# A change to a kernel

A Trainium2 kernel in raw Bass. Each change is traced through the code before it is run; then its result is given, and at the end why.

## The inputs

From the reference program:

~~~python
D_MODEL = 1024
BATCH = 1
SEQ = 512
DEPTH = 1
CHUNK = 64
EPS = 1e-6
NEG_INF = -1e30
CONV_CH = 512
CONV_K = 31
N_Q_HEADS = 8
N_KV_HEADS = 2
HEAD_DIM = 64
Q_GROUP = N_Q_HEADS // N_KV_HEADS
ATTN_WIDTH = N_Q_HEADS * HEAD_DIM
KV_WIDTH = N_KV_HEADS * HEAD_DIM
WINDOW = 128
WINDOW_CHUNKS = WINDOW // CHUNK
BAND = WINDOW_CHUNKS * CHUNK
N_BRANCH = 2
OFF_CONV = 0
OFF_Q = OFF_CONV + 2 * CONV_CH
OFF_K = OFF_Q + ATTN_WIDTH
OFF_V = OFF_K + KV_WIDTH
OFF_GATE = OFF_V + KV_WIDTH
IN_COLS = OFF_GATE + N_BRANCH * D_MODEL
PEER_HEADS = 8
PEER_NKEYS = 128
PEER_N = PEER_NKEYS * PEER_NKEYS
PEER_QDIM = 256
PEER_HALF = PEER_QDIM // 2
PEER_TOPK = 16
PEER_BLOCK = 128
N_MOD = 6
kernel_name = "hybrid_conv_swa_peer_block"
_drawn_inputs = setup_inputs
def setup_inputs(seed: int = 0) -> dict:
    key = jax.random.key(seed)
    ks = jax.random.split(key, 24)
    f32 = jnp.float32
    nrm = lambda k, shape, sc: jax.random.normal(k, shape, f32) * sc
    return {
        "x": nrm(ks[0], (BATCH, SEQ, D_MODEL), 1.0),
        "c": nrm(ks[1], (BATCH, D_MODEL), 1.0),
        "w_ada": nrm(ks[2], (DEPTH, D_MODEL, N_MOD * D_MODEL), D_MODEL ** -0.5),
        "b_ada": nrm(ks[3], (DEPTH, N_MOD * D_MODEL), 0.02),
        "g_norm1": 1.0 + nrm(ks[4], (DEPTH, D_MODEL), 0.02),
        "w_in": nrm(ks[5], (DEPTH, D_MODEL, IN_COLS), D_MODEL ** -0.5),
        "w_dw": nrm(ks[6], (DEPTH, CONV_K, CONV_CH), CONV_K ** -0.5),
        "b_dw": nrm(ks[7], (DEPTH, CONV_CH), 0.02),
        "ln_g": 1.0 + nrm(ks[8], (DEPTH, CONV_CH), 0.02),
        "ln_b": nrm(ks[9], (DEPTH, CONV_CH), 0.02),
        "w_conv_out": nrm(ks[10], (DEPTH, CONV_CH, D_MODEL), CONV_CH ** -0.5),
        "w_attn_out": nrm(ks[11], (DEPTH, ATTN_WIDTH, D_MODEL), ATTN_WIDTH ** -0.5),
        "attn_sinks": nrm(ks[12], (DEPTH, N_Q_HEADS), 0.5),
        "w_out": nrm(ks[13], (DEPTH, D_MODEL, D_MODEL), D_MODEL ** -0.5),
        "g_norm2": 1.0 + nrm(ks[14], (DEPTH, D_MODEL), 0.02),
        "w_pq": nrm(ks[15], (DEPTH, D_MODEL, PEER_HEADS * PEER_QDIM), D_MODEL ** -0.5),
        "sub_keys": nrm(ks[16], (DEPTH, PEER_HEADS, 2, PEER_NKEYS, PEER_HALF), PEER_HALF ** -0.5),
        "peer_u": nrm(ks[17], (DEPTH, PEER_N, D_MODEL), D_MODEL ** -0.5),
        "peer_v": nrm(ks[18], (DEPTH, PEER_N, D_MODEL), PEER_TOPK ** -0.5),
        "g_final": 1.0 + nrm(ks[19], (D_MODEL,), 0.02),
    }
def setup_inputs(seed=0):
    import zlib
    import numpy as np
    out = dict(_drawn_inputs(seed))
    spreads = {}
    factors = {'b_ada': 2.745,
     'g_norm1': 5.462,
     'b_dw': 6.081,
     'ln_g': 27.589,
     'ln_b': 27.118,
     'attn_sinks': 8.0,
     'g_norm2': 16.569,
     'g_final': 7.839}
    for name, (base, spread) in spreads.items():
        noise = np.random.default_rng([zlib.crc32(name.encode()), seed]).standard_normal(out[name].shape)
        drawn = base * np.exp(spread * noise) if base else spread * noise
        out[name] = jnp.asarray(drawn.astype(out[name].dtype))
    for name, factor in factors.items():
        out[name] = (out[name] * factor).astype(out[name].dtype)
    return out
~~~

## The kernel

This version passes the check below. Parts that the changes do not touch are left out, as marked.

~~~python
import math
import numpy as np
import concourse.bass as bass
from concourse import mybir
from contextlib import ExitStack
P = 128
D = 1024
T = 512
KT = D // P
TB = T // P
CT = 4
TAPS = 31
# ... lines 13 to 16 left out
PH = 8
NK = 128
TOPK = 16
SLOTS = PH * TOPK
# ... lines 21 to 24 left out
DB = TB - 1
DT = DB * P
XT = NK
HT = 32
PIECES = DT // HT
# ... lines 30 to 38 stand in the diff
TURNS = XT // BODY
P_CONV, P_QKV, P_GATE, P_PROJ, P_WOUT, P_PQ, STREAM = 0, 4, 7, 15, 19, 23, 31
FRONT = 2 * P_PROJ
HIS = 3
AHEAD = 2
MODS = 6
CHUNKS = MODS * KT
# ... lines 46 to 54 left out
N_PQ = N_RMS2 + 1
N_LIST = N_PQ + 2 * PH
BANKS = 4
def build(nc, stream, wada, skT, xT, cols, rows, biasd, identd, puT, pu, pv, gmat, hsave, out):
# ... lines 59 to 61 left out
    with ExitStack() as ctx:
        def sb(name, shape, dt=f32):
            return ctx.enter_context(nc.sbuf_tensor(name, shape, dt))
        def sem(name):
            return ctx.enter_context(nc.semaphore(name))
        place = ExitStack()
        place.enter_context(nc.sbuf_tensor("under_mid", [P, 16 * D], f32))
# ... lines 69 to 72 left out
        place.enter_context(nc.sbuf_tensor("under_alo", [P, 4 * D], f32))
# ... lines 74 to 78 left out
        wring = big[:, 0:8 * D].rearrange("p (s j k c) -> p s j k c", s=4, j=2, k=KT)
        hT = big[:, 8 * D:12 * D].rearrange("p (k t) -> p k t", k=KT)
        nT = big[:, 12 * D:16 * D].rearrange("p (k t) -> p k t", k=KT)
        mid = big[:, 16 * D:22 * D]
        low = sb("low", [P, 4 * D])
        skw = low[:, 2 * D:4 * D].rearrange("p (h n) -> p h n", n=NK)
# ... lines 85 to 89 left out
        ones = sb("ones", [P, P])
# ... lines 91 to 166 left out
        Q = mid[:, :]
        qh = Q[:, 0:4 * T].rearrange("p (e s t) -> p e s t", e=2, s=2)
# ... lines 169 to 183 left out
        diag = sq[:, :, :].rearrange("p a (q c) -> p (a q) c", c=P)
# ... lines 185 to 188 left out
        piece = big[:, 2 * D:10 * D].rearrange("p (a i t) -> p a i t", a=PRING, i=NK)
        ohj = low[:, 0:2 * D].rearrange("p (s j) -> p s j", j=NK)
        ohi = low[:, 2 * D:4 * D].rearrange("p (s j) -> p s j", j=NK)
        lists = att[:, 0:3 * DT].rearrange("p (q t) -> p q t", q=3)
        ugap = [big[:, q * D:(q + 1) * D] for q in GPLACE]
        aside = att[:, 1216:1216 + (GAP - KEPT) * DT].rearrange("p (n t) -> p n t", n=GAP - KEPT)
# ... lines 195 to 198 left out
        yout = row
        graw = att[:, 0:8 * DT].rearrange("p (s h a t) -> p s h a t", s=2, h=PIECES, a=4)
        gel = att[:, 8 * DT:10 * DT].rearrange("p (s t) -> p s t", s=2)
        ps = ctx.enter_context(nc.psum_tensor("ps", [P, 8, 512], f32))
        PT_B, O_B = ps[:, 6, :], ps[:, 7, :]
        MOD = ps[:, 7, 0:MODS * KT]
        MOD2 = ps[:, 3, KEYS:KEYS + MODS * KT]
        MOD3 = ps[:, 7, 0:MODS * KT]
        def w_count(p):
            return 16 * (p // 4 + 1)
        small_here = sem("small_here")
        x_here = sem("x_here")
        skw_here = sem("skw_here")
        ident_here = sem("ident_here")
        late_here = sem("late_here")
        vt_ready, vtok_done, vtok_ready = sem("vt_ready"), sem("vtok_done"), sem("vtok_ready")
# ... lines 215 to 224 left out
        tile_done = sem("tile_done")
        bank_free = [sem(f"bank_free{b}") for b in range(BANKS)]
        mod_done = sem("mod_done")
        mod_ready = sem("mod_ready")
# ... lines 229 to 245 left out
        sc_done, sc_ready, sc_free = sem("sc_done"), sem("sc_ready"), sem("sc_free")
# ... lines 247 to 251 left out
        oh_ready, oh_used, g_taken = sem("oh_ready"), sem("oh_used"), sem("g_taken")
        piece_out = [sem(f"piece_out{k}") for k in range(PRING)]
        side_done, side_free = sem("side_done"), sem("side_free")
        h_saved, h_here = [sem(f"h_saved{e}") for e in range(2)], sem("h_here")
        u_here, v_here, g_here = ([sem(f"{w}_here{e}") for e in range(2)] for w in "uvg")
        ugap_here = [sem(f"ugap_here{q}") for q in range(8)]
        early_moved, ulo_early = sem("early_moved"), sem("ulo_early")
        uhi_ready, ulo_ready, vhi_ready, vlo_ready = (sem(f"{w}_ready") for w in ("uhi", "ulo", "vhi", "vlo"))
        u_done, v_done = sem("u_done"), sem("v_done")
        gel_ready, a_ready, ahi_ready, alo_ready = (sem(f"{w}_ready") for w in ("gel", "a", "ahi", "alo"))
        idx_ready = sem("idx_ready")
        g_last = sem("g_last")
# ... lines 264 to 270 left out
        def freed(eng, n):
            eng.wait_ge(bank_free[n % BANKS], n // BANKS + 1)
        block = ctx.enter_context(nc.Block())
        @block.sync
        def _(sp):
# ... lines 276 to 290 left out
            sp.dma_start(hT, xT).then_inc(x_here, 16)
# ... lines 292 to 325 left out
            sp.dma_start(skw, skT).then_inc(skw_here, 16)
            for p in range(P_PQ, STREAM):
                load_pair(p)
            def load_u(n, e):
                sp.dma_start(uraw[:, e, :], puT[bass.ds(n, 1), :, :].rearrange("a p f -> (a p) f")
                             ).then_inc(u_here[e], 16)
            for n in range(GAP):
# ... lines 333 to 342 stand in the diff
                    if rest_after(n) == p:
                        sp.wait_ge(ulo_early, n - GAP + 1)
                        load_u(n + 2, n % 2)
                if p % 8 == 7:
                    k = p // 8
                    sp.wait_ge(g_taken, p + 1 + 4)
# ... lines 349 to 363 stand in the diff
                             pv[bass.ds((g * BODY + 2 * e) * P, 2 * P), :].rearrange("(a p) f -> p a f", p=P)
                             ).then_inc(v_here[e % 2], 16)
            def load_g(g, q):
                sp.wait_ge(a_ready, g * BODY + 4 * q + 4)
                sp.dma_start(graw[:, (q + 1) % 2, :, :, :].rearrange("p h a t -> p h (a t)"),
                             gmat[:, :, bass.ds((g * BODY + 4 * q) * HT, 4 * HT)].rearrange("h p f -> p h f")
                             ).then_inc(g_here[(q + 1) % 2], 16)
            def load_turn(g, last=False, first=False):
                i = 0
                for e in range(BODY // 2):
                    if first and e == 2:
                        for k in range(PRING):
                            sp.wait_ge(piece_out[k], 16 * (PIECES // PRING))
# ... lines 377 to 385 left out
            sp.wait_ge(ulo_early, EARLY - GAP + 1)
# ... lines 387 to 399 left out
        def _(pool):
            nc.gpsimd.memset(ones[:, :], 1.0).then_inc(consts, 1)
# ... lines 402 to 410 left out
            nc.gpsimd.sem_inc(sel_free, 1)
            STEPS = 9
            def select_half(h, e, half, done):
                n = [half * 5]
                def pstep(ins):
# ... lines 416 to 418 left out
                    nc.gpsimd.sem_inc(pool_turn, 1)
# ... lines 420 to 436 left out
            with pool.Fori(0, PH // 2 - 1) as h2:
                for e in range(2):
                    select(h2 * 2 + e, e, h2 * (2 * STEPS) + e * STEPS)
            select(PH - 2, 0, (PH - 2) * STEPS)
            def fetch(table, it, r0, first=False):
                for half in range(2):
                    if not first or half:
                        pool.wait_ge(row_used, it * (2 * DOTS) + (r0 + half * DOTS - ROWBUF + 1))
                    nc.gpsimd.tensor_copy(islot[:, half, :], eidx[:, bass.ds(it * (2 * DOTS) + half * DOTS, DOTS)]
                                          ).then_inc(slot_copied, 1)
                    pool.wait_ge(slot_copied, it * 2 + (r0 // DOTS + half + 1))
                    nc.gpsimd.sem_inc(pool_turn, 1)
                    for s in range(DOTS):
                        r = half * DOTS + s
                        if s and not (first and r < ROWBUF):
                            pool.wait_ge(row_used, it * (2 * DOTS) + (r0 + r - ROWBUF + 1))
                            nc.gpsimd.sem_inc(pool_turn, 1)
                        nc.gpsimd.indirect_dma_start(
                            out=row[:, r % ROWBUF, :], out_offset=None, in_=table,
                            in_offset=bass.IndirectOffsetOnAxis(ap=islot[:, half, s:s + 1], axis=0)
                            ).then_inc(row_here[r % ROWBUF], 16)
# ... lines 458 to 464 stand in the diff
            with pool.Fori(0, SLOTS // (2 * DOTS)) as it:
                fetch(pv, it, SLOTS)
        @block.tensor
        def _(pe):
            def bank(n):
                if n >= BANKS:
                    pe.wait_ge(bank_free[n % BANKS], n // BANKS)
                return ps[:, n % BANKS, :]
            def column_sum(o, sq0, k, count):
                pe.wait_ge(sq_ready, sq0 + k + 1)
                mm = nc.tensor.matmul(o, ones[:, :], sq[:, (sq0 + k) % 2, :], start=(k == 0), stop=(k == count - 1))
                mm.then_inc(sq_used if k < count - 1 else tile_done, 1)
            def column_sums(n, sq0, count):
                o = bank(n)
                for k in range(count):
                    column_sum(o, sq0, k, count)
            def eat(i):
                q, k = divmod(i, KT)
                pe.wait_ge(ada_here[SLOT[i]], ada_count(i))
                for c in range(KT):
                    mm = nc.tensor.matmul(MOD[:, q * KT + c:q * KT + c + 1], ada_slot(i)[:, c * P:(c + 1) * P],
                                          cond[:, k:k + 1], start=False, stop=False)
                mm.then_inc(ada_eaten, 1)
            def modulation(q):
                pe.wait_ge(macc_ready, q + 1)
                for c in range(KT):
                    mm = nc.tensor.matmul((MOD if q < 2 else MOD2 if q == 2 else MOD3)[:, q * KT + c:q * KT + c + 1],
                                          macc[q][:, c * P:(c + 1) * P], ones[:, 0:1], start=(q >= 2),
                                          stop=(q >= 2 or (q == 1 and c == KT - 1)))
                return mm
            def product(o, lhs, rhs, count=KT, begins=False, need=None):
                for k in range(count):
                    if need is not None:
                        pe.wait_ge(n_ready, need + k + 1)
                    mm = nc.tensor.matmul(o, lhs(k), rhs(k), start=(k == 0), stop=(k == count - 1))
                    if begins and k == 0:
                        mm.then_inc(pair_begun, 1)
                return mm
            def three(o, j, k, begins=False):
                hi, lo = whi[j % HIS][:, k * P:(k + 1) * P], wlo[:, j // 2 % 4, j % 2, k, :]
                for w, a in ((hi, ahi), (hi, alo), (lo, ahi)):
                    mm = nc.tensor.matmul(o, w, a[:, k, :], start=(k == 0 and w is hi and a is ahi),
                                          stop=(k == KT - 1 and w is lo))
                    if begins and w is hi and a is ahi:
                        mm.then_inc(pair_begun, 1)
                return mm
            def front_tile(o, j):
                pe.wait_ge(wlo_ready, j + 1)
                for k in range(KT):
                    mm = three(o, j, k, begins=(j % 2 == 0 and k == 0))
# ... lines 515 to 517 left out
            nc.tensor.matmul(MOD[:, 0:2 * KT], zeros[:, :], ones[:, 0:2 * KT], start=True, stop=False)
            column_sums(N_RMS1, 0, KT)
            modulation(0)
            for i in DIRECT:
                eat(i)
            modulation(1).then_inc(mod_done, 1)
            pe.wait_ge(wlo_ready, 2)
            pair = [bank(N_CONV), bank(N_CONV + 1)]
            for k in range(KT):
                pe.wait_ge(n1lo_ready, k + 1)
                for j in range(2):
                    mm = three(pair[j], j, k, begins=(j == 0 and k == 0))
                    if k == KT - 1:
                        mm.then_inc(tile_done, 1)
            for j in range(2, 2 * P_GATE):
                mm = front_tile(bank(N_CONV + j), j)
                mm.then_inc(tile_done, 1)
# ... lines 535 to 540 left out
            pe.wait_ge(mod_ready, 1)
# ... lines 542 to 544 left out
            def att_scores(a):
# ... lines 546 to 548 left out
                if a == 3:
                    modulation(2).then_inc(mod_done, 1)
# ... lines 551 to 592 left out
            pe.wait_ge(mod_ready, 2)
            def attn_projection(d):
# ... lines 595 to 602 left out
                mm = product(ps[:, 4 + d % 4, :], lambda k: wring[:, p % 4, d % 2, CT + k, :], lambda k: attnT[:, k, :], CT,
                             begins=(d % 2 == 0))
# ... lines 605 to 609 left out
            mm.then_inc(tile_done, 1)
# ... lines 611 to 615 left out
            for d in range(KT):
# ... lines 617 to 619 left out
                mm = product(bank(N_PROJ + d), lambda k: wring[:, p % 4, d % 2, k, :], lambda k: y[:, k, :], CT,
                             begins=(d % 2 == 0))
                mm.then_inc(tile_done, 1)
            for d in range(KT):
# ... lines 624 to 632 left out
                        if d % 2 == 0 and k == 0 and a is hi and b == 0:
                            mm.then_inc(pair_begun, 1)
                mm.then_inc(tile_done, 1)
            pe.wait_ge(attn_merged, KT)
            modulation(3)
# ... lines 638 to 683 stand in the diff
                if not early:
                    pe.wait_ge(ulo_ready, n - (EARLY - 1))
                else:
                    pe.wait_ge(ulo_early, n - GAP + 1)
                pe.wait_ge(gel_ready, n + 1)
                for k in range(KT):
                    hi, lo = (Us[:, e, w, k * P:(k + 1) * P] for w in range(2))
                    for a, b in ((hi, 0), (hi, 1), (lo, 0)):
                        mm = nc.tensor.matmul(ps[:, 6 + e, 0:DT], a, xs[:, b, k, :],
# ... lines 693 to 699 stand in the diff
            pe.wait_ge(xlo_ready, KT)
            pe.wait_ge(side_free, 2 * TB + 4)
            for n in range(GAP - 1):
                hidden_gap(n)
            pe.wait_ge(list_in, 1)
            for q, src in enumerate((isel, jsel, gw)):
# ... lines 706 to 709 left out
                mm.then_inc(tile_done, 1)
            hidden_gap(GAP - 1)
            for q in range(3):
                freed(pe, N_LIST + q)
            nc.tensor.sem_inc(oh_used, 12)
            for i in range(GROUPS):
                c = i % 4
                pe.wait_ge(oh_ready, i + 1)
                pe.wait_ge(g_taken, i + 1)
                for t in range(4):
                    mm = nc.tensor.matmul(ps[:, c, t * P:(t + 1) * P], ohj[:, 4 * c + t, :], ohi[:, 4 * c + t, :],
                                          start=True, stop=True)
                mm.then_inc(oh_used, 1)
                for n in range(GAP, EARLY):
# ... lines 724 to 744 left out
            pe.wait_ge(g_taken, GROUPS + 4)
# ... lines 746 to 750 left out
        def _(act):
# ... lines 752 to 754 left out
            def squares(src, n0, used, count, need):
                for k in range(count):
# ... lines 757 to 759 left out
                    f(sq[:, (n0 + k) % 2, :], src(k), ACT.Square).then_inc(sq_ready, 1)
            def root(n, count):
                act.wait_ge(tile_done, n + 1)
                f(std, ps[:, n % BANKS, :], ACT.Sqrt, bias=eps[:, 0:1], scale=1.0 / count
                  ).then_inc(bank_free[n % BANKS], 1)
# ... lines 765 to 773 left out
            def w_round(j):
                p = j // 2
                act.wait_ge(w_here[p % 4], w_count(p))
                if HIS <= j < 2 * P_GATE + HIS:
                    act.wait_ge(tile_done, N_CONV + j - HIS + 1)
                elif j >= HIS:
                    act.wait_ge(gate_done, j - HIS - 2 * P_GATE + 1)
                f(whi[j % HIS], wring[:, p % 4, j % 2, :, :].rearrange("p k c -> p (k c)"), ACT.Copy).then_inc(whi_ready, 1)
# ... lines 782 to 788 left out
            act.wait_ge(mod_ready, 1)
# ... lines 790 to 792 left out
            for j in range(2 * P_GATE):
                n = N_CONV + j
                act.wait_ge(tile_done, n + 1)
                if j < 2 * CT:
                    if j % 2:
# ... lines 798 to 800 left out
                        f(sg[:, m % 2, :], ps[:, n % BANKS, :], ACT.Sigmoid).then_inc(bank_free[n % BANKS], 1)
                else:
                    c = j - 2 * CT
                    dst = vT if c == 0 else kT[:, :] if c == 1 else qT[:, c - 2, :]
                    f(dst, ps[:, n % BANKS, :], ACT.Copy, scale=HD ** -0.5 if c >= 2 else 1.0
                      ).then_inc(bank_free[n % BANKS], 1)
                    if c == 0:
                        act.wait_ge(bank_free[n % BANKS], n // BANKS + 1)
                        nc.scalar.sem_inc(vt_ready, 1)
                    if c == 2:
                        act.wait_ge(vtok_done, 1)
                        f(vtok[:, :, :].rearrange("p b d -> p (b d)"), PT_B, ACT.Copy).then_inc(vtok_ready, 1)
                w_round(j + HIS)
            def att_evac(a):
# ... lines 815 to 818 left out
                f(view(ptsb[:, a % 2, :, :].rearrange("p c q -> p (c q)")), view(PT_B), ACT.Copy).then_inc(pt_ready, 1)
# ... lines 820 to 823 left out
            def gate_evac(a):
                act.wait_ge(gate_done, a + 1)
                f(gates[:, a, :], ps[:, 4 + a % 2, :], ACT.Copy).then_inc(gate_taken, 1)
# ... lines 827 to 864 left out
            def wout_round(d):
                p = P_WOUT + d // 2
                act.wait_ge(w_here[p % 4], w_count(p))
                if d >= 2:
                    act.wait_ge(tile_done, N_WOUT + d - 1)
                f(wparts[:, d % 2, 0, :], wring[:, p % 4, d % 2, :, :].rearrange("p k c -> p (k c)"), ACT.Copy
                  ).then_inc(wout_hi, 1)
            for k in range(KT):
# ... lines 873 to 876 left out
                f(mparts[:, 0, k, :], gates[:, k, :], ACT.Copy).then_inc(merged_hi, 1)
            def square(k):
# ... lines 879 to 881 left out
                f(sq[:, k % 2, :], hT[:, k, :], ACT.Square).then_inc(sq_ready, 1)
# ... lines 883 to 888 left out
            act.wait_ge(mod_ready, 4)
            modulate()
            for k in range(KT):
                act.wait_ge(n_ready, k + 1)
                f(xs[:, 0, k, :], nT[:, k, P:T], ACT.Copy).then_inc(xhi_ready, 1)
            for half in range(2):
                act.wait_ge(side_done, half + 1)
                f(g2row[:, half * T:(half + 1) * T], ps[:, 6 + half, :], ACT.Copy).then_inc(side_free, 1)
            nc.scalar.sem_inc(sc_ready, 1)
            nc.scalar.sem_inc(sc_free, 2)
            for e in range(2):
                nc.scalar.sem_inc(h_saved[e], 16)
            def round_u(n, e, g):
                act.wait_ge(u_here[e], g * 16 + 16)
                act.wait_ge(u_done, n + 1)
                f(Us[:, e, 0, :], uraw[:, e, :], ACT.Copy).then_inc(uhi_ready, 1)
            def two_heads(h2, last=False):
                h = h2 * 2
                for e in range(2):
                    for half in range(2):
                        n0 = N_PQ + 2 * e + half
                        act.wait_ge(tile_done, h * 2 + n0 + 1)
                        f(qh[:, e, half, :], ps[:, n0 % BANKS, :], ACT.Copy).then_inc(bank_free[n0 % BANKS], 1)
                    act.wait_ge(sc_done, h + e + 1)
                    act.wait_ge(sc_free, h + e + 1)
                    for c in range(2):
                        i = f(sc[:, e, 4 * c:4 * c + 4, :].rearrange("p r n -> p (r n)"), ps[:, 4 + c, :], ACT.Copy)
                    i.then_inc(sc_ready, 1)
                    act.wait_ge(side_done, h + e + 3)
                    act.wait_ge(h_saved[e], h2 * 16 + 16)
                    f(n_tok[:, e * T:(e + 1) * T], ps[:, 6 + e, :], ACT.Copy).then_inc(side_free, 1)
                    act.wait_ge(side_free, h + e + 3)
                    act.dma_start(hsave[:, bass.ds((h + e) * T, T)], n_tok[:, e * T:(e + 1) * T]).then_inc(h_saved[e], 16)
            with act.Fori(0, PH // 2 - 1) as h2:
                two_heads(h2)
            act.wait_ge(xlo_ready, KT)
            nc.scalar.sem_inc(u_done, 2)
# ... lines 926 to 932 stand in the diff
                act.wait_ge(h_saved[half], 16 * (TB + 1))
                f(n_tok[:, half * T:(half + 1) * T], ps[:, 6 + half, :], ACT.Copy).then_inc(side_free, 1)
            def gelu_early(n):
                act.wait_ge(u_done, n + 1 + 2)
                f(aside[:, n - KEPT, :] if KEPT <= n < GAP else early[:, n, :], ps[:, 6 + n % 2, 0:DT], ACT.Gelu
                  ).then_inc(gel_ready, 1)
            for n in range(GAP):
                if n == GAP - 3:
                    act.wait_ge(sm_in, 1)
                    f(gw[:, :, :, :], gw[:, :, :, :], ACT.Exp).then_inc(sm_exp, 1)
                if n == GAP - 1:
                    for q in (0, 2):
                        i = N_LIST + q
                        act.wait_ge(tile_done, i + 1)
                        f(lists[:, q, :], ps[:, i % BANKS, 0:DT], ACT.Copy).then_inc(bank_free[i % BANKS], 1)
                gelu_early(n)
                if n + 2 >= GAP:
                    round_u(n + 2, n % 2, (n + 2) // 2)
            nc.scalar.sem_inc(g_taken, 4)
            for i in range(GROUPS):
                c, k = i % 4, i // 8
                if i % 8 == 0 and k >= PRING:
                    act.wait_ge(piece_out[k % PRING], 16 * (k // PRING))
# ... lines 956 to 961 stand in the diff
                    if rest_after(n) == i:
                        gelu_early(n)
                        if n >= GAP + 1:
                            round_u(n + 1, (n + 1) % 2, (n + 1) // 2)
            act.wait_ge(g_taken, GROUPS + 4)
            f(graw[:, 1, PIECES - 1, :, :], piece[:, (PIECES - 1) % PRING, 0:4, :], ACT.Copy).then_inc(g_last, 1)
            nc.scalar.sem_inc(ulo_ready, 1)
            nc.scalar.sem_inc(alo_ready, 3)
            nc.scalar.sem_inc(v_done, 2)
            nc.scalar.sem_inc(vlo_ready, 4)
            nc.scalar.sem_inc(a_ready, 8)
# ... lines 973 to 977 left out
            def dense_turn(g, last=False):
                for d in range(BODY):
# ... lines 980 to 984 left out
                    if d % EVERY != EVERY - 1:
                        i = d - d // EVERY
                        act.wait_ge(u_done, g * LATE + (EARLY + i + 1 + 2))
                        before = 3 if d % EVERY < 2 else 2
                        act.wait_ge(alo_ready, o + (1 + 3 - before))
                        f(gel[:, i % 2, :], ps[:, 6 + i % 2, 0:DT], ACT.Gelu).then_inc(gel_ready, 1)
                    act.wait_ge(v_here[d // 2 % 2], g * (BODY * 4) + (d // 4 + 1) * 16)
                    act.wait_ge(v_done, o + 1)
                    f(Vs[:, d % 2, 0, :], vraw[:, d // 2 % 2, d % 2, :], ACT.Copy).then_inc(vhi_ready, 1)
# ... lines 994 to 1005 left out
        def _(dve):
            v = nc.vector
            count = [0]
            def step(ins):
                count[0] += 1
                ins.then_inc(dve_step, 1)
            def settled():
                dve.wait_ge(dve_step, count[0])
            def scale_rows(stage, between=None):
                n = N_RMS2 if stage else N_RMS1
                freed(dve, n)
                step(v.reciprocal(rstd, std))
                settled()
# ... lines 1019 to 1026 stand in the diff
            def chunk(i):
                q, k = divmod(i, KT)
                dve.wait_ge(ada_here[SLOT[i]], ada_count(i))
                if k == (3 if q == 1 else 0):
                    op = v.tensor_scalar(macc[q], ada_slot(i), cond[:, k:k + 1], None, ALU.mult)
# ... lines 1032 to 1036 left out
                else:
                    op.then_inc(macc_ready, 1)
                    dve.wait_ge(macc_ready, q + 1)
                    v.sem_inc(ada_used, 1)
            def n1_fp32(k):
                dve.wait_ge(n1hi_ready, k + 1)
                step(v.tensor_scalar(nT[:, k, :], nT[:, k, :], coef[:, 0, k:k + 1], mod[:, k:k + 1], ALU.mult, ALU.add))
            def n1_rest(k, at):
                dve.wait_ge(dve_step, at)
                v.tensor_tensor(alo[:, k, :], nT[:, k, :], ahi[:, k, :].bitcast(f32), ALU.subtract).then_inc(n1lo_ready, 1)
            def w_rest(j):
                dve.wait_ge(whi_ready, j + 1)
                v.tensor_tensor(wlo[:, j // 2 % 4, j % 2, :, :].rearrange("p k c -> p (k c)"),
                                wring[:, j // 2 % 4, j % 2, :, :].rearrange("p k c -> p (k c)"),
                                whi[j % HIS].bitcast(f32), ALU.subtract).then_inc(wlo_ready, 1)
            def glu(m):
                n = N_CONV + 2 * m
                dve.wait_ge(tile_done, n + 1)
                freed(dve, n + 1)
                v.tensor_tensor(u[:, m, TAPS - 1:PADT], ps[:, n % BANKS, :], sg[:, m % 2, :], ALU.mult
                                ).then_inc(bank_free[n % BANKS], 1)
            tap_end, tap_next, tap_open = [0] * CT, [0] * CT, [0]
            def taps(count):
                for _ in range(count):
# ... lines 1061 to 1066 left out
                    if k == 0:
                        dve.wait_ge(bank_free[(N_CONV + 2 * m) % BANKS], (N_CONV + 2 * m) // BANKS + 1)
# ... lines 1069 to 1084 left out
            def first_coefficients():
                dve.wait_ge(mod_done, 1)
                step(take_mod(MOD, 0, 2 * KT))
                settled()
                v.scalar_tensor_tensor(coef[:, 0, :], mod[:, KT:2 * KT], 1.0, g1, ALU.add, ALU.mult).then_inc(mod_ready, 1)
# ... lines 1090 to 1098 left out
            dve.wait_ge(mod_ready, 1)
# ... lines 1100 to 1121 left out
            for a in range(TB * PAIRS):
# ... lines 1123 to 1126 left out
                if a == 3:
                    dve.wait_ge(mod_done, 2)
                    take_mod(MOD2, 2 * KT, 3 * KT).then_inc(mod_ready, 1)
# ... lines 1130 to 1155 left out
            dve.wait_ge(tile_done, N_LN + 1)
            v.tensor_scalar(rstd, ps[:, N_LN % BANKS, :], 1.0 / (CT * P), None, ALU.mult
                            ).then_inc(bank_free[N_LN % BANKS], 1)
# ... lines 1159 to 1183 left out
            for d in range(KT):
# ... lines 1185 to 1187 left out
                dve.wait_ge(tile_done, n + 1)
                v.tensor_tensor(gates[:, d, :], ps[:, n % BANKS, :], gates[:, d, :], ALU.mult
                                ).then_inc(bank_free[n % BANKS], 1)
# ... lines 1191 to 1206 left out
            dve.wait_ge(mod_ready, 2)
            for d in range(KT):
                n = N_WOUT + d
                dve.wait_ge(tile_done, n + 1)
                v.scalar_tensor_tensor(hT[:, d, :], ps[:, n % BANKS, :], mod[:, 2 * KT + d:2 * KT + d + 1], hT[:, d, :],
                                       ALU.mult, ALU.add).then_inc(bank_free[n % BANKS], 1)
# ... lines 1213 to 1215 left out
                    chunk(5 * KT - 2 + 2 * d)
                    chunk(5 * KT - 2 + 2 * d + 1)
                if d >= 2:
                    sum_square(d - 1)
            sum_square(KT - 1)
# ... lines 1221 to 1227 stand in the diff
                    v.scalar_tensor_tensor(coef[:, 1, :], mod[:, 4 * KT:5 * KT], 1.0, g2, ALU.add, ALU.mult
                                           ).then_inc(mod_ready, 1)
            scale_rows(1, second_coefficients)
            dve.wait_ge(mod_done, 4)
            step(take_mod(MOD3, 5 * KT, 6 * KT))
            settled()
            for k in range(KT):
                i = v.tensor_scalar(diag[:, k, :], ident[:, :], mod[:, 5 * KT + k:5 * KT + k + 1], None, ALU.mult)
            i.then_inc(mod_ready, 1)
            step(v.memset(c15, 15))
            base = count[0]
            per = [0]
# ... lines 1240 to 1242 left out
            def hsettled(h, lag=0):
                dve.wait_ge(dve_step, h * STEPS + base + (per[0] - lag))
                v.sem_inc(dve_turn, 1)
# ... lines 1246 to 1259 left out
            def two_heads(h2, last=False):
                h = h2 * 2
                per[0] = 0
                for e in range(2):
# ... lines 1264 to 1318 left out
                    if not final:
                        dve.wait_ge(sc_ready, h + e + 3)
                        v.sem_inc(dve_turn, 1)
# ... lines 1322 to 1334 left out
            dve.wait_ge(sc_ready, 2)
# ... lines 1336 to 1345 left out
            dve.wait_ge(pos_ready, PH)
# ... lines 1347 to 1358 left out
            dve.wait_ge(sel_free, PH)
            v.tensor_tensor(gv, gv, gsum[:, :].unsqueeze(2).broadcast_to([P, TB * PH, TOPK]), ALU.mult
                            ).then_inc(list_in, 1)
            v.scalar_tensor_tensor(eidx[:, :], isel[:, 0, :, :].rearrange("p h k -> p (h k)"), float(NK),
                                   jsel[:, 0, :, :].rearrange("p h k -> p (h k)"), ALU.mult, ALU.add
                                   ).then_inc(idx_ready, 1)
            dve.wait_ge(tile_done, N_LIST + 2)
            v.tensor_copy(lists[:, 1, :], ps[:, (N_LIST + 1) % BANKS, 0:DT]).then_inc(bank_free[(N_LIST + 1) % BANKS], 1)
# ... lines 1367 to 1372 left out
            for i in range(GROUPS):
                c = i % 4
                dve.wait_ge(oh_used, i + 1 + 8)
                v.tensor_tensor(ohj[:, 4 * c:4 * c + 4, :], iotan[:, :].unsqueeze(1).broadcast_to([P, 4, NK]),
                                lists[:, 1, 4 * i:4 * i + 4].unsqueeze(2).broadcast_to([P, 4, NK]), ALU.is_equal)
                for t in range(4):
                    tok = 4 * i + t
                    mm = v.tensor_scalar(ohi[:, 4 * c + t, :], iotan[:, :], lists[:, 0, tok:tok + 1],
                                         lists[:, 2, tok:tok + 1], ALU.is_equal, ALU.mult)
                mm.then_inc(oh_ready, 1)
                for n in range(GAP, EARLY):
# ... lines 1384 to 1390 stand in the diff
                                ).then_inc(ulo_ready, 1)
            def weigh(g, d):
                o, a = g * BODY + d, d % 2
                if d % EVERY == EVERY - 1:
                    act_t = early[:, bass.ds(g * (BODY // EVERY) + d // EVERY, 1), :].rearrange("p a t -> p (a t)")
# ... lines 1396 to 1399 left out
                dve.wait_ge(g_here[(d // 4 + 1) % 2], g * 32 + (d // 8 + 1) * 16)
                ga = act_t.rearrange("p (h t) -> p h t", h=PIECES)
                v.tensor_tensor(ga, ga, graw[:, (d // 4 + 1) % 2, :, d % 4, :], ALU.mult).then_inc(a_ready, 1)
                dve.wait_ge(v_done, o + 1)
                dve.wait_ge(a_ready, o + (1 + 8))
                v.sem_inc(dve_turn, 1)
# ... lines 1406 to 1416 left out
            def dots_out(g):
                dve.wait_ge(row_used, g * DOTS + DOTS)
                v.tensor_copy(dots[:, bass.ds(g * DOTS, DOTS)], dot1[:, :]).then_inc(dots_ready, 1)
# ... lines 1420 to 1503 left out
def kernel(x, c, w_ada, b_ada, g_norm1, w_in, w_dw, b_dw, ln_g, ln_b, w_conv_out, w_attn_out, attn_sinks, w_out,
# ... lines 1505 to 1535 left out
    gmat = nc.dram_tensor("gmat", (PIECES, P, NK * HT), _mybir.dt.float32, kind="Internal").ap()
# ... lines 1537 to 1540 left out
~~~

## The check

Each version is built for the chip and then run in the instruction-level simulator with its race detector on. The run must end, and the outputs must be finite and agree with the reference within bounds. A version can fail by a data race, a semaphore race, a deadlock, NaN or inf, wrong values, a read of memory that it has not written, or a refusal by the build. The simulator fills memory that was never written with NaN and refuses most reads of bytes that still belong to an earlier tile.

## Change 1, to the kernel above

~~~diff
--- before.py
+++ after.py
@@ -30,9 +30,9 @@
 PRING = 2
 EVERY = 4
 EARLY = XT // EVERY
-GAP = 8
+GAP = 9
 KEPT = 5
-GPLACE = (6, 7, 0, 1, 2, 3, 6, 7)
+GPLACE = (6, 7, 0, 1, 2, 3, 6, 7, 2)
 GROUPS = DT // 4
 BODY = 16
 LATE = BODY - BODY // EVERY
@@ -333,10 +333,10 @@
                 if n < 6:
                     sp.wait_ge(pair_begun, STREAM + 2 + n // 2)
                 else:
-                    sp.wait_ge(u_done, n - 6 + 1 + 2)
+                    sp.wait_ge(u_done, max(q for q in range(n) if GPLACE[q] == GPLACE[n]) + 1 + 2)
                 sp.dma_start(ugap[n], puT[n, :, :]).then_inc(ugap_here[GPLACE[n]], 16)
+            sp.wait_ge(u_done, 4 + 2)
             for n in range(GAP, GAP + 2):
-                sp.wait_ge(u_done, n - GAP + 3 + 2)
                 load_u(n, n % 2)
             for p in range(GROUPS):
                 for n in range(GAP, EARLY):
@@ -349,15 +349,18 @@
                     sp.dma_start(gmat[k:k + 1, :, :].rearrange("a p f -> (a p) f"),
                                  piece[:, k % PRING, :, :].rearrange("p i t -> p (i t)")
                                  ).then_inc(piece_out[k % PRING], 16)
+                if p == GROUPS - 10:
+                    for k in range(PRING):
+                        sp.wait_ge(piece_out[k], 16 * (PIECES // PRING - 1))
+                    sp.wait_ge(early_moved, 1)
+                    sp.dma_start(graw[:, 1, 0:PIECES - 2, :, :].rearrange("p h a t -> p h (a t)"),
+                                 gmat[0:PIECES - 2, :, 0:4 * HT].rearrange("h p f -> p h f")).then_inc(g_here[1], 16)
                 if p == GROUPS - 5:
                     sp.wait_ge(piece_out[0], 16 * (PIECES // PRING))
-                    sp.wait_ge(piece_out[1], 16 * (PIECES // PRING - 1))
-                    sp.wait_ge(early_moved, 1)
+                    sp.wait_ge(g_last, 1)
                     for e in range(2):
                         sp.dma_start(vraw[:, e, :, :], pv[2 * e * P:(2 * e + 2) * P, :].rearrange("(a p) f -> p a f", p=P)
                                      ).then_inc(v_here[e], 16)
-                    sp.dma_start(graw[:, 1, 0:PIECES - 1, :, :].rearrange("p h a t -> p h (a t)"),
-                                 gmat[0:PIECES - 1, :, 0:4 * HT].rearrange("h p f -> p h f")).then_inc(g_here[1], 16)
             def load_v(g, e):
                 sp.wait_ge(vlo_ready, g * BODY + 2 * e + 2)
                 sp.dma_start(vraw[:, e % 2, :, :],
@@ -458,7 +461,7 @@
             pool.wait_ge(idx_ready, 1)
             for k in range(PRING):
                 pool.wait_ge(piece_out[k], 16 * (PIECES // PRING))
-            pool.wait_ge(g_last, 1)
+            pool.wait_ge(g_last, 2)
             fetch(pu, 0, 0, True)
             with pool.Fori(1, SLOTS // (2 * DOTS)) as it:
                 fetch(pu, it, 0)
@@ -638,46 +641,49 @@
             pe.wait_ge(sum_ready, KT - 1)
             nc.tensor.matmul(bank(N_RMS2), ones[:, :], std, start=True, stop=True).then_inc(tile_done, 1)
             modulation(4).then_inc(mod_done, 1)
+            modulation(5).then_inc(mod_done, 1)
             def transposed(i, src, b, half):
                 pe.wait_ge(side_free, i - 1)
                 for q in range(4):
                     mm = nc.tensor.transpose(ps[:, 6 + i % 2, q * P:(q + 1) * P],
                                              src[:, 4 * half + q, b * P:(b + 1) * P], ident[:, :])
                 mm.then_inc(side_done, 1)
-            for r in range(2):
-                for s in range(4):
-                    p = P_PQ + 4 * r + s
+            def pq_tile(w, j):
+                r, s = divmod(w, 4)
+                p, n0 = P_PQ + w, N_PQ + 2 * s + j
+                if j == 0:
                     pe.wait_ge(w_here[p % 4], w_count(p))
-                    for j in range(2):
-                        n0 = N_PQ + 2 * s + j
-                        pe.wait_ge(bank_free[n0 % BANKS], r * 2 + n0 // BANKS)
-                        mm = product(ps[:, n0 % BANKS, :], lambda k: wring[:, p % 4, j, k, :], lambda k: nT[:, k, :],
-                                     begins=j == 0, need=0 if r == s == j == 0 else None)
-                        mm.then_inc(tile_done, 1)
-                        if r == s == j == 0:
-                            modulation(5).then_inc(mod_done, 1)
-                    if r == s == 0:
-                        pe.wait_ge(mod_ready, 5)
-                        for half in range(2):
-                            for q in range(4):
-                                mm = nc.tensor.matmul(ps[:, 6 + half, q * P:(q + 1) * P], ones[:, :],
-                                                      diag[:, 4 * half + q, :], start=True, stop=True)
-                            mm.then_inc(side_done, 1)
-                    pe.wait_ge(bank_free[(N_PQ + 2 * s) % BANKS], r * 2 + (N_PQ + 2 * s) // BANKS + 1)
-                    pe.wait_ge(bank_free[(N_PQ + 2 * s + 1) % BANKS], r * 2 + (N_PQ + 2 * s + 1) // BANKS + 1)
-                    pe.wait_ge(sc_ready, r * 4 + s + 1)
-                    if r == s == 0:
-                        pe.wait_ge(skw_here, 16)
-                    for b in range(TB):
-                        for half in range(2):
-                            mm = nc.tensor.matmul(
-                                ps[:, 4 + b // 2, ((b % 2) * 2 + half) * NK:((b % 2) * 2 + half + 1) * NK],
-                                qh[:, s % 2, half, b * P:(b + 1) * P],
-                                skw[:, bass.ds(r * 8 + 2 * s + half, 1), :].rearrange("p a n -> p (a n)"),
-                                start=True, stop=True)
-                    mm.then_inc(sc_done, 1)
-                    w = r * 4 + s
-                    transposed(2 + w, hT, w // 2, w % 2)
+                pe.wait_ge(bank_free[n0 % BANKS], r * 2 + n0 // BANKS)
+                mm = product(ps[:, n0 % BANKS, :], lambda k: wring[:, p % 4, j, k, :], lambda k: nT[:, k, :],
+                             begins=j == 0, need=0 if w == j == 0 else None)
+                mm.then_inc(tile_done, 1)
+            def scores(w):
+                r, s = divmod(w, 4)
+                pe.wait_ge(bank_free[(N_PQ + 2 * s) % BANKS], r * 2 + (N_PQ + 2 * s) // BANKS + 1)
+                pe.wait_ge(bank_free[(N_PQ + 2 * s + 1) % BANKS], r * 2 + (N_PQ + 2 * s + 1) // BANKS + 1)
+                pe.wait_ge(sc_ready, w + 1)
+                if w == 0:
+                    pe.wait_ge(skw_here, 16)
+                for b in range(TB):
+                    for half in range(2):
+                        mm = nc.tensor.matmul(
+                            ps[:, 4 + b // 2, ((b % 2) * 2 + half) * NK:((b % 2) * 2 + half + 1) * NK],
+                            qh[:, s % 2, half, b * P:(b + 1) * P], skw[:, 2 * w + half, :], start=True, stop=True)
+                mm.then_inc(sc_done, 1)
+                transposed(2 + w, hT, w // 2, w % 2)
+            for w in range(PH):
+                pq_tile(w, 0)
+                if w > 0:
+                    scores(w - 1)
+                pq_tile(w, 1)
+                if w == 0:
+                    pe.wait_ge(mod_ready, 5)
+                    for half in range(2):
+                        for q in range(4):
+                            mm = nc.tensor.matmul(ps[:, 6 + half, q * P:(q + 1) * P], ones[:, :],
+                                                  diag[:, 4 * half + q, :], start=True, stop=True)
+                        mm.then_inc(side_done, 1)
+            scores(PH - 1)
             for half in range(2):
                 transposed(2 + 2 * TB + half, nT, 0, half)
             def hidden(n, e, early=False):
@@ -693,7 +699,7 @@
                                               start=(k == 0 and a is hi and b == 0), stop=(k == KT - 1 and a is lo))
                 mm.then_inc(u_done, 1)
             def hidden_gap(n):
-                pe.wait_ge(ugap_here[GPLACE[n]], 16 if n < 6 else 32)
+                pe.wait_ge(ugap_here[GPLACE[n]], 16 * GPLACE[:n + 1].count(GPLACE[n]))
                 pe.wait_ge(gel_ready, n + 1)
                 mm = product(ps[:, 6 + n % 2, 0:DT], lambda k: ugap[n][:, k * P:(k + 1) * P], lambda k: nT[:, k, P:T])
                 mm.then_inc(u_done, 1)
@@ -926,7 +932,7 @@
             nc.scalar.sem_inc(gel_ready, 2)
             nc.scalar.sem_inc(uhi_ready, GAP)
             for e in range(2):
-                nc.scalar.sem_inc(u_here[e], 16 * (GAP // 2))
+                nc.scalar.sem_inc(u_here[e], 16 * ((GAP + 1 - e) // 2))
             two_heads(PH // 2 - 1, True)
             for half in range(2):
                 act.wait_ge(side_done, 3 + 2 * TB + half)
@@ -956,6 +962,9 @@
                 act.wait_ge(oh_used, i + 1 + 12)
                 f(piece[:, k % PRING, :, i % 8 * 4:i % 8 * 4 + 4].rearrange("p i t -> p t i"),
                   ps[:, c, :].rearrange("p (t i) -> p t i", t=4), ACT.Copy).then_inc(g_taken, 1)
+                if i == GROUPS - 9:
+                    act.wait_ge(g_taken, i + 1 + 4)
+                    f(graw[:, 1, PIECES - 2, :, :], piece[:, (PIECES - 2) % PRING, 0:4, :], ACT.Copy).then_inc(g_last, 1)
                 if i == 8:
                     f(early[:, KEPT:GAP, :], aside, ACT.Copy).then_inc(early_moved, 1)
                 for n in range(GAP, EARLY):
@@ -1019,8 +1028,10 @@
                 for k in range(KT):
                     if stage and k == 0:
                         dve.wait_ge(gate_done, 2 * KT)
+                    if stage and between:
+                        between(k)
                     v.tensor_tensor(nT[:, k, :], hT[:, k, :], rstd, ALU.mult).then_inc(scaled, 1)
-                    if between:
+                    if between and not stage:
                         between(k)
             def take_mod(src, c0, c1):
                 return v.tensor_tensor(mod[:, c0:c1], src[:, c0:c1], b_ada[:, c0:c1], ALU.add)
@@ -1221,7 +1232,7 @@
             for k in range(4, KT):
                 freed(dve, N_WOUT + k)
             def second_coefficients(k):
-                if k == 2:
+                if k == 0:
                     dve.wait_ge(mod_done, 3)
                     take_mod(MOD3, 3 * KT, 5 * KT).then_inc(mod_ready, 1)
                     dve.wait_ge(mod_ready, 3)
@@ -1384,7 +1395,7 @@
                     if rest_after(n) == i:
                         rest_early(n)
             rest_early(EARLY)
-            dve.wait_ge(g_last, 1)
+            dve.wait_ge(g_last, 2)
             def rest_u(n, e):
                 dve.wait_ge(uhi_ready, n + 1)
                 v.tensor_tensor(Us[:, e, 1, :], uraw[:, e, :], Us[:, e, 0, :].bitcast(f32), ALU.subtract
~~~

### Trace

1. Hunks in order.
   - Constants: GAP 9, and GPLACE gains a ninth entry, 2. `aside` becomes 4 rows.
   - SP `ugap` loads: the `u_done` waits are reformed, and `load_u(9)` and `load_u(10)` follow one wait.
   - SP group loop: the `graw` load moves to p = 86 with ten pieces; `vraw` at p = 91 waits `g_last`.
   - Pool: waits `g_last` 2.
   - PE: `modulation(5)` moves up beside `modulation(4)` (bank 7, `mod_done`). The query tiles are split so `scores(w-1)` falls between the two tiles of w (banks 0-3, 4/5, 6/7).
   - `hidden_gap`: wait from a count.
   - ACT: `u_here` seeds, and an extra copy into `graw[:, 1, 10]` at i = 87.
   - DVE: `between` runs before the scale in stage 1, coefficients are taken at k = 0, and `g_last` 2 is awaited.

2. GPLACE slots. n = 6 has earlier use q = 0, wait 3. n = 7 has q = 1, wait 4. n = 8 has q = 4, wait 7. `u_done` is seeded with 2, so 7 means `hidden_gap(4)` has completed; it was the last reader of slot 2. `hidden_gap(8)` waits `ugap_here[2]` at 16·2 = 32, and slots 6 and 7 give 16, then 32. The counts match.

3. Slot 2 is big[2D:3D], inside `piece` slot 0 (2D to 6D). Can ACT write piece 0 while `hidden_gap(8)` reads? ACT waits `oh_used` ≥ 13 at i = 0. That needs the group 0 matmul, which PE issues after `hidden_gap(8)`, and matmuls complete in program order. Closed.

4. `load_u(9, 1)` and `load_u(10, 0)` wait `u_done` ≥ 6, so `hidden_gap(3)` is done. The old waits were 5 for e = 0 and 6 for e = 1, so 6 covers both halves. Seeds: `u_here[0]` = 16·5 = 80 and `u_here[1]` = 16·4 = 64. `round_u(9, 1, 4)` waits 80 = 64 + 16. `round_u(10, 0, 5)` waits 96 = 80 + 16. Later `round_u(11, 1, 5)` waits 96 and `round_u(12, 0, 6)` waits 112, which the next loads give. The definition of `rest_after` and the placement of `Us` and `early` are left out.

5. `aside` is att[1216:2752]; `lists` ends at 1152 and `gel` starts at 3072. `graw[1]` starts at 1536, and its DMA covers pieces 0 to 9, 1536 to 2816. It waits `early_moved`, raised by the ACT copy that reads `aside`. ACT's own pieces 10 and 11 lie at 2816 to 3072, disjoint from both. Other tenants of att at that time are not printed.

6. The p = 86 load reads `gmat[0:10]`. Pieces 0 to 9 are issued at p = 7, 15, ..., 79, five per semaphore, so both reach 80, and piece 10 is issued only at p = 87. The wait is met by full counts only. At i = 87 ACT waits `g_taken` ≥ 92 = 4 + 88, then copies piece slot 0 and raises `g_last` to 1. SP at p = 91 waits `piece_out[0]` ≥ 96 and `g_last` ≥ 1 before `vraw`, so the extra ACT read is covered. ACT reaches i = 87 without anything SP issues from p = 91 on, so no cycle arises. DVE and Pool wait 2, after the last copy. Both increments come from ACT in order.

7. Split query tiles. `pq_tile(w, 0)` needs the bank used by tile w-2, j = 0. ACT evacuated that before it waited `sc_done` for w-2, and `scores(w-2)` was issued one turn earlier. `scores(w-1)` needs the two evacuations of w-1, which ACT makes after finishing w-2. First: tile 0,0; tile 0,1; diag products; tile 1,0; scores 0. Middle, w = 4: r = 1, so waits grow by 2, matching two uses per bank for each r. Last: `scores(7)` follows the loop. `qh[e]` is rewritten for w+2 only after ACT passed `sc_done` for w+1. Side banks: `transposed(2+w)` waits `side_free` ≥ w+1, and the diag products still come first. `begins` fires once per pair, after the previous pair's second tile. No deadlock appears.

8. Stage 1 order on DVE. Nothing PE needs for `mod_done` 3 depends on the scaled rows: `macc_ready` 6 is raised during the d loop (last chunk 38 + 2·4 + 1 = 47). The coefficients raise `mod_ready` 3 and 4 as before. No cycle.

9. The moved `modulation(5)`. It writes MOD3, `ps[:, 7, 0:MODS * KT]`, columns 40 to 47, all partitions. Directly before it stands `modulation(4).then_inc(mod_done, 1)`, which brings `mod_done` to 3. DVE at k = 0 does `dve.wait_ge(mod_done, 3)` and `take_mod(MOD3, 3 * KT, 5 * KT)`, reading columns 24 to 39 of bank 7. What keeps the two apart? Formerly `modulation(5)` followed the first query product, which waits `n_ready` up to 8. Those values need `coef[:, 1]` and `mod_ready` 4, hence the DVE read had finished. That chain went with the move.

10. Is another edge left? `modulation(5)` waits only `macc_ready` 6, raised before the read. DVE before the read waits `bank_free` of N_RMS2, raised by ACT after a tile that precedes `modulation(4)`, and `gate_done`, also older. DVE waits `mod_done` 4 only after `scale_rows`. So no line orders the bank 7 write against the bank 7 read. The columns are disjoint, but the Trainium skill's PSUM page says a TensorE write and a VectorE read in one bank and quadrant collide whatever the columns, and asks for a semaphore guard by bank. Square root and reciprocal usually give PE time to finish, but elapsed time is not an order.

11. Later reads are sound: columns 40 to 47 are taken after `mod_done` 4, and the next bank 7 write waits `mod_ready` 5. `diag` overlays `sq`, whose PE readers precede `modulation(4)`.

12. Weighing. Counts, slots and the new loads close on printed lines. The only fault found is the unordered bank 7 pair, met at the start of the second norm. The bytes differ, so values would stay right, and a detector going by bytes alone would let it pass. The forecast is a PSUM bank conflict reported as a data race.

Verdict before the run: it fails with a data race (chance of passing: 36 in 100).

### Result

The version failed with a data race.

~~~text
PsumBankConflict: PSUM bank conflict (core 0): DVE READ(ps) and the earlier PE WRITE(ps) both use PSUM bank 7, partitions 0-31, and nothing orders them: the earlier instruction is PE instruction #1214 and engine DVE is only synchronized with PE instructions through #1206.
Prior Instruction I-2611 :  PE Matmult out=[dt.float32@ps_set+3631:[[4096, 128], [1, 1]]] in=[dt.float32@ones_set:[[128, 128], [1, 1]], dt.float32@work_set+7160:[[7800, 128], [1, 128]]] start_tensor_calc=True stop_tensor_calc=True tile_size=(128, 128) tile_position=(0, 0)  update:S[mod_done]++1
Current Instruction I-8618 : DVE TensorTensor wait:S[mod_done]>=3 out=[dt.float32@mod_set+24:[[48, 128], [1, 16]]] in=[dt.float32@ps_set+3608:[[4096, 128], [1, 16]], dt.float32@colv_set+24:[[208, 128], [1, 16]]] op=AluOpType.add  update:S[mod_ready]++1
~~~

## Trying a fix

Steps 9 and 10 found it. PE #1214 writes `ps_set+3631`, column 47, the last product of `modulation(5)`. The DVE read from `ps_set+3608`, column 24, waits only `mod_done` 3, which covers PE through #1206, the end of `modulation(4)`. The wait must be 4.

~~~diff
--- before.py
+++ after.py
@@ -1234,5 +1234,5 @@
             def second_coefficients(k):
                 if k == 0:
-                    dve.wait_ge(mod_done, 3)
+                    dve.wait_ge(mod_done, 4)
                     take_mod(MOD3, 3 * KT, 5 * KT).then_inc(mod_ready, 1)
                     dve.wait_ge(mod_ready, 3)
~~~

At 4, all eight products of `modulation(5)` are complete before DVE reads bank 7. PE issues them directly after `modulation(4)`, needing only `macc_ready` 6, raised before `scale_rows(1, second_coefficients)`, so no cycle arises. The later wait for 4 is already met. The next bank 7 write still waits `mod_ready` 5. What remains is a hidden second fault in the split query tiles, the ninth gap slot or the `graw` loads, where some placements are not printed. Chance of passing: 73 in 100.

The patched version passed the check.

The run confirms that waiting for `mod_done` 4 clears the reported pair; the patched version was not run on a chip. The wait cures the fault. It gives up the overlap of the q = 5 products with the coefficient step. The later `dve.wait_ge(mod_done, 4)` is now redundant. That `macc_ready` 6 comes before `scale_rows` rests on a loop condition left out, though the run ended. Bank 7 shows no other printed place to mend.

## Why change 1 failed

The deciding rule is one of bank and quadrant, not of bytes: the check's message states it, and the Trainium skill's PSUM page agrees that a TensorE write and a VectorE read there collide even at disjoint columns.

Before the change, `modulation(5)` followed a query product that waits `n_ready` up to 8, so the DVE read likely lay before it; the link to the coefficients rests on left-out lines.

A chip would be exposed too, to an error status and wrong data in the read, if the two overlap in time; that overlap was not run.

The trace in hindsight. The trace's forecast was right, and step 10 closed the alternatives.

Step 12 is false of a chip in "The bytes differ, so values would stay right": the PSUM page reports mostly wrong data for colliding readers, disjoint columns included.

The recounted numbers in steps 2 to 7 hold: waits 3, 4 and 7, seeds 80 and 64, `graw` pieces 0 to 9 at 1536 to 2816, `g_taken` 92. Step 8 takes its last chunk, 47, from a loop whose condition is left out. Step 9's link from `n_ready` to the coefficients also rests on left-out lines.

The patched version keeps the new GAP, `graw` and split-tile code and the early place of `modulation(5)`. It passes with them together, so no hidden fault showed there in the simulator; no hunk was tested alone.

To carry over. When an access to PSUM is moved, list the waits it leaves behind and check every access by another engine to the same bank and quadrant, even at other columns, for an order that remains.
